# A change to a kernel

A Trainium2 kernel in Tile. Each change is traced through the code before it is run; then its result is given, and at the end why.

## The inputs

From the reference program:

~~~python
D_MODEL = 1024
BATCH = 1
SEQ = 512
DEPTH = 2
N_MIXERS = 3
POOL_WINDOWS = (2, 4, 8, 16)
POOL_GROUPS = len(POOL_WINDOWS)
POOL_GROUP_DIM = D_MODEL // POOL_GROUPS
SGU_CHUNK = 128
SGU_WIDTH = D_MODEL
SGU_HEAD_DIM = 128
SGU_HEADS = SGU_WIDTH // SGU_HEAD_DIM
MLA_HEADS = 16
MLA_Q_LORA = 256
MLA_KV_LORA = 128
MLA_NOPE = 128
MLA_ROPE = 64
MLA_V = 128
ROPE_THETA = 10000.0
Q_BLOCK = 128
D_FF = 4 * D_MODEL
RMS_EPS = 1e-6
LN_EPS = 1e-5
MAX_POS_OFFSET = 4096
N_POOL_LAYERS = len(range(0, DEPTH, N_MIXERS))
N_SGU_LAYERS = len(range(1, DEPTH, N_MIXERS))
N_MLA_LAYERS = len(range(2, DEPTH, N_MIXERS))
kernel_name = 'hybrid_pool_sgu_mla_decoder'
~~~

The reference program's inputs, by name, type and shape:

~~~text
x: float32 [1, 512, 1024]
c: float32 [1, 1024]
positions: int32 [1, 512]
ada_w: float32 [2, 1024, 6144]
ada_b: float32 [2, 6144]
norm_mix_g: float32 [2, 1024]
norm_mlp_g: float32 [2, 1024]
pool_w: float32 [1, 4, 256, 256]
pool_scale: float32 [1, 1024]
sgu_w_in: float32 [1, 1024, 2048]
sgu_ln_g: float32 [1, 1024]
sgu_ln_b: float32 [1, 1024]
sgu_w_s: float32 [1, 8, 128, 128]
sgu_b_s: float32 [1, 8, 128]
sgu_w_out: float32 [1, 1024, 1024]
mla_w_dq_dkv: float32 [0, 1024, 448]
mla_q_norm_g: float32 [0, 256]
mla_kv_norm_g: float32 [0, 128]
mla_w_uq: float32 [0, 256, 3072]
mla_w_ukv: float32 [0, 128, 4096]
mla_w_o: float32 [0, 2048, 1024]
mlp_w1: float32 [2, 1024, 4096]
mlp_w2: float32 [2, 4096, 1024]
final_g: float32 [1024]
~~~

## The kernel

This version passes the check below. Parts that the changes do not touch are left out, as marked.

~~~python
from contextlib import ExitStack
import concourse.bass as bass
import concourse.tile as tile
from concourse import mybir
from concourse._compat import with_exitstack
F32 = mybir.dt.float32
F32R = mybir.dt.float32r
AF = mybir.ActivationFunctionType
ALU = mybir.AluOpType
PSUM = bass.MemoryType.PSUM
PE = mybir.EngineType.PE
P = 128
D = 1024
S = 512
KD = D // P
NT = S // P
HEADS = 8
RMS_EPS = 1e-6
LN_EPS = 1e-5
SWEEP = 7
# ... lines 21 to 26 stand in the diff
    return 24 * n + 2 * k
def c_sh(n, k):
    return 24 * n + 2 * k + 1
def c_g(n, k):
    return 24 * n + 16 + k
LOADS = """
    x m20 ag2 m22 m21 m23 gt11 pw2 gt10 m12 m10 m13 m11 m33 ag0 m01 pw1 m02 m00 m03 m32 m30 ag3 pw0 m31
    n11 pw3 raw0 n00 n21 n01 raw1
"""
# ... lines 36 to 42 left out
GM = [0, 2, 3]
GT = [1]
BUSY = {"rowc": 10, "gm2": 7, "win2": 3, "gm3": 2, "rb": 2, "sweep": 4}
EARLY = 2
@with_exitstack
def decoder_kernel(ctx: ExitStack, tc: tile.TileContext, xtok, vecs, rows, fgrow, ada0, adag, ada1, pool_w, w1s, w1f, w1b, w2, w_v, w_u, w_o, wsT, lnp, bs, out):
    nc = tc.nc
    V, A, G, T = nc.vector, nc.scalar, nc.gpsimd, nc.tensor
    ctx.enter_context(tc.manual_schedule(engines={PE}))
    big = ctx.enter_context(tc.tile_pool(name="big", bufs=1))
    w4 = ctx.enter_context(tc.tile_pool(name="w4", bufs=3))
    wts = ctx.enter_context(tc.tile_pool(name="wts", bufs=5))
    cp = ctx.enter_context(tc.tile_pool(name="cp", bufs=1))
    sm = ctx.enter_context(tc.tile_pool(name="sm", bufs=3))
    ps = ctx.enter_context(tc.tile_pool(name="ps", bufs=4, space=PSUM))
    xz = ctx.enter_context(tc.tile_pool(name="xz", bufs=4, space=PSUM))
    ALL = slice(None)
    tok = [slice(P * t, P * t + P) for t in range(NT)]
    def shift(pool, words):
        if words % LINE:
            pool.tile([P, words % LINE], F32, name="shift", tag=f"shift{len(shifts)}", bufs=1)
            shifts.append(words)
# ... lines 65 to 67 left out
    def bank(name, pool=None):
        pool = pool or ps
        return pool.tile([P, S], F32, name=name, tag="mm" if pool is ps else "xz")
# ... lines 71 to 75 left out
    G.memset(mhalf, -0.5)
    ident = cp.tile([P, P], F32, name="ident")
    G.memset(ident, 0.0)
    G.affine_select(out=ident, in_=ident, compare_op=ALU.not_equal, fill=1.0, base=0, pattern=[[-1, P]], channel_multiplier=1)
# ... lines 80 to 82 left out
    def slot(tag, shape, name, dt=F32):
        pool = big if tag in ("P0", "P1", "P2", "P3", "R0", "R1", "R2", "S6", "S7") else late[0]
        return pool.tile(shape, dt, name=name, tag=tag)
    def hparts(tags):
        return [slot(t, [P, 2, 2, S], "hb", F32R) for t in tags]
    h_ = hparts(["P0", "P1", "P2", "P3"])
    x_ = [slot(f"R{h}", [P, 2, D], f"x{h}") for h in range(2)]
    slot("R2", [P, 8, 256], "pad")
    h32 = [slot(f"S{6 + j}", [P, 4, S], "h32") for j in range(2)]
    cb = big.tile([P, D], F32, name="cb", tag="cb")
    gb = big.tile([P, D], F32, name="gb", tag="gb")
    shift(big, 16)
    def X(t):
        return x_[t // 2][:, t % 2]
    def H(k, c):
        return h_[k // 2][:, 0, k % 2, c], h_[k // 2][:, 1, k % 2, c]
    def H2(k, c):
        return h_[k // 2][:, 0, :, c], h_[k // 2][:, 1, :, c]
# ... lines 101 to 108 stand in the diff
        return wts.tile([P, D], dt, name=tag, tag=tag)
    def wpair():
        return wtile("wh"), wtile("wl")
    def split(r, n=1):
        h, l = wpair()
        for q in range(n):
            c = slice(D // n * q, D // n * (q + 1))
            A.activation(h[:, c], r[:, c], AF.Copy)
            V.tensor_tensor(l[:, c], r[:, c], f32(h[:, c]), ALU.subtract)
        return h, l
    def cut(hl_, *ix):
        return hl_[0][ix], hl_[1][ix]
    def mm3(o, w, m, first, last, two={}, **kw):
        (wh, wl), (mh, ml) = w, m
        for q, (a, b) in enumerate(((wl, mh), (wh, ml), (wh, mh))):
            at = two.get(q)
            for c in (slice(0, at), slice(at, None)) if at else (ALL,):
                T.matmul(o[:, c], a, b[:, c], start=first and q == 0 and not c.start, stop=last and q == 2 and c.stop is None, **kw)
    def finish_mods(i, b, pm):
        V.tensor_tensor(mods[i][:, 2 * b : 2 * b + 2], pm, vec[:, V_ADAB + 48 * i + 2 * b : V_ADAB + 48 * i + 2 * b + 2], ALU.add)
        n, q = divmod(b, 12)
        if q < 8:
            g0 = (V_MIX, V_MLP)[n] + 8 * i + q
            V.scalar_tensor_tensor(scl[i][n][:, q : q + 1], mod(i, 2 * b), 1.0, vec[:, g0 : g0 + 1], ALU.add, ALU.mult)
    pmv = {}
    def ada_tile(i, t, src, get):
        r = get()
        nc.sync.dma_start(r, src)
        b, j = divmod(t, 2)
        if j == 0:
            pmv[i, b] = sm.tile([P, 2], F32, name="pmv", tag="pmv")
        V.scalar_tensor_tensor(r, r, 1.0, cb, ALU.mult, ALU.mult, accum_out=pmv[i, b][:, j : j + 1])
        if j == 1:
            finish_mods(i, b, pmv.pop((i, b)))
    def get4():
        return w4.tile([P, D], F32, name="ada", tag="w4")
    def ada_pair(i, b, src, tag):
        r = slot(tag, [P, 2, D], "ada")
        nc.sync.dma_start(r, src.rearrange("q p c -> p q c"))
        pm = sm.tile([P, 2], F32, name="pmv", tag="pmv")
        for j in range(2):
            V.scalar_tensor_tensor(r[:, j], r[:, j], 1.0, cb, ALU.mult, ALU.mult, accum_out=pm[:, j : j + 1])
        finish_mods(i, b, pm)
    dram = ctx.enter_context(tc.tile_pool(name="dram", bufs=1, space=bass.MemoryType.DRAM))
    def spread_cols(cols, name):
        po = bank("pb")[0:KD, 0:P]
        T.transpose(po, cols, ident)
        r = sm.tile([KD, P], F32, name="line", tag="line", bufs=1)
        A.activation(r, po, AF.Copy)
        line = dram.tile([KD, P], F32, name=name)
        G.dma_start(line, r)
        G.dma_start(gb, line.rearrange("(o k) p -> o (k p)", o=1).to_broadcast([P, D]))
    xd = {}
    def spill(h):
        xd[h] = dram.tile([P, 2, D], F32, name=f"xd{h}")
        G.dma_start(xd[h], x_[h])
    def reload(h, tag):
        x_[h] = slot(tag, [P, 2, D], f"x{h}")
        nc.sync.dma_start(x_[h], xd[h])
    def power(v, n):
        r = sm.tile([P, n], F32, name="rr", tag=f"rr{n}")
        G.tensor_tensor(r, v, mhalf[:, 0:n], ALU.pow)
        return r
    def rsqrt(src, mul, eps, n):
        v = sm.tile([P, n], F32, name="rv", tag=f"rv{n}")
        V.tensor_scalar(v, src, mul, eps, ALU.mult, ALU.add)
        return power(v, n)
    with (
        tc.tile_pool(name="st", bufs=1) as st,
        tc.tile_pool(name="st2", bufs=2) as st2,
        tc.manual_schedule(engines={mybir.EngineType.DVE, mybir.EngineType.Activation, mybir.EngineType.SP}),
    ):
# ... lines 181 to 185 left out
        for g in range(4):
            G.memset(band[:, :, g], 1.0 / (2 << g))
        m = band.rearrange("p n g w -> p (n g) w")
        G.affine_select(out=m, in_=m, compare_op=ALU.is_ge, fill=0.0, base=0, pattern=[[0, 8], [1, W]], channel_multiplier=-1)
        for g in range(4):
            m = band[:, :, g]
            G.affine_select(out=m, in_=m, compare_op=ALU.is_ge, fill=0.0, base=(2 << g) - 1, pattern=[[0, 2], [-1, W]], channel_multiplier=1)
# ... lines 193 to 195 left out
        def edges():
            for g in range(4):
                win = 2 << g
                m = band[:, 0, g, : win - 1]
                V.scalar_tensor_tensor(m, edge[:, : win - 1], float(win), m, ALU.mult, ALU.mult)
            m = band.rearrange("p n g w -> p (n g) w")[:, :, 0:P]
            V.tensor_tensor(m, m, ident.unsqueeze(1).to_broadcast([P, 8, P]), ALU.subtract)
        ss = cp.tile([P, NT], F32, name="ss")
        sqs = {e: st.tile([P, D], F32, name=f"sq{j}") for j, e in enumerate((V, A))}
        def squares(out, t, c, on):
            j = sqs[on][:, 0 : c.stop - c.start]
            if on is A:
                A.activation(j, X(t)[:, c], AF.Square, scale=D**-0.5, accum_out=out)
            else:
                V.scalar_tensor_tensor(j, X(t)[:, c], 1.0 / D, X(t)[:, c], ALU.mult, ALU.mult, accum_out=out)
        ca = st.tile([P, KD], F32, name="ca")
        A.activation(ca, vec[:, V_C : V_C + KD], AF.Silu)
        cab = st.tile([P, KD, P], F32, name="cab")
        psb = st.tile([P, D], F32, name="psb")
        def busy(name, o, what=None):
            what = cab.rearrange("p k c -> p (k c)") if what is None else what
            n = min(256, what.shape[-1])
            for _ in range(BUSY.get(name, 0)):
                T.matmul(o[:, 0:n], ones, what[:, 0:n], start=True, stop=True)
        def spread_row(o, r, f):
            for n in range(2):
                pc = bank("pc")
                if (r, n) == (0, 0):
                    busy("rowc", pc, ones)
                T.matmul(pc, ones[32 * r : 32 * r + 1, :], row[32 * r : 32 * r + 1, S * n : S * n + S], start=True, stop=True)
# ... lines 226 to 236 left out
        tiles, taken, nslot = {}, {tag: [] for tag in ("w4", "wh", "wl")}, [0]
        queue = LOADS.split()
        pw = st.tile([P, KD, 256], F32, name="pw")
        def places(name):
            kind = name.rstrip("0123456789")
# ... lines 242 to 244 left out
        def load(name):
            kind, d = name.rstrip("0123456789"), [int(c) for c in name if c.isdigit()]
            for j, (pool, tag) in enumerate(places(name)):
                r = pool.tile([P, D], F32, name="ada", tag=tag) if pool is w4 else wtile(tag, F32)
                src = {"ag": lambda g: adag[GM.index(g), j], "m": lambda g, q: ada0[4 * g + q], "gt": lambda g, q: ada0[32 + 2 * GT.index(g) + q], "n": lambda k, q: ada0[16 + 2 * k + q]}[kind]
# ... lines 250 to 287 left out
        def gm(g):
            po = pgs[g] = bank("pg", xz)[:, 0:256]
# ... lines 290 to 312 left out
        def windows(g):
            for k in (2 * g, 2 * g + 1):
                po = pqs[k] = bank("pq")
# ... lines 316 to 324 left out
        def product(g):
            for h in range(2):
                po = pos[g, h] = bank("po", xz).rearrange("p (t c) -> p t c", t=2)
# ... lines 328 to 334 left out
        def add(g, h):
            c = slice(256 * g, 256 * g + 256)
            V.tensor_tensor(x_[h][:, :, c], x_[h][:, :, c], pos.pop((g, h)), ALU.add)
# ... lines 338 to 347 left out
        def turned(g):
            for k in (2 * g, 2 * g + 1):
                A.activation(xf(k), pxs.pop(k), AF.Copy)
# ... lines 351 to 356 left out
        def n_fin(k):
            for q in range(2):
                c, b = c_sc(1, k) + q, V_ADAB + c_sc(1, k) + q
                A.activation(mod(0, c), pm2[k][:, q : q + 1], AF.Identity, bias=vec[:, b : b + 1])
            g = vec[:, V_MLP + k : V_MLP + k + 1]
            A.activation(scl[0][1][:, k : k + 1], mod(0, c_sc(1, k)), AF.Identity, scale=g, bias=g)
        def sweep_load(k):
            r = st2.tile([P, D], F32, name="raw", tag="raw")
            nc.sync.dma_start(r[:, 0 : P * SWEEP], w1s[k])
            wk[k] = [r[:, 0 : P * SWEEP]]
        def sweep_hi(k):
            wk[k] += [t[:, 0 : P * SWEEP] for t in wpair()]
            A.activation(wk[k][1], wk[k][0], AF.Copy)
        def sweep_lo(k):
            V.tensor_tensor(wk[k][2], wk[k][0], f32(wk[k][1]), ALU.subtract)
# ... lines 372 to 374 left out
        def sum3():
            V.tensor_reduce(s3, ssg[:, :, 0:3], mybir.AxisListType.X, ALU.add)
            V.tensor_scalar(s3, s3, RMS_EPS, None, ALU.add)
        def tot():
            V.tensor_tensor(s3, s3, ssg[:, :, 3], ALU.add)
            rt.append(power(s3, NT))
        def spread_norms():
            rbs.append(bank("rb", xz))
            busy("rb", rbs[0])
            for t in range(NT):
                r = rt[1][:, t : t + 1]
                if t % 2:
                    V.tensor_scalar(diag[:, t], ident, r, None, ALU.mult)
                else:
                    A.activation(diag[:, t], ident, AF.Copy, scale=r)
                T.matmul(rbs[0][:, tok[t]], ones, diag[:, t], start=True, stop=True)
        def norm_hi(k):
            t = xf(k)
            V.scalar_tensor_tensor(t, t, scl[0][1][:, k : k + 1], rbs[0], ALU.mult, ALU.mult)
            A.activation(H(k, ALL)[0], t, AF.Identity, bias=mod(0, c_sh(1, k)))
        def norm_lo(k):
            h, l = H(k, ALL)
            V.scalar_tensor_tensor(l, xf(k), mod(0, c_sh(1, k)), f32(h), ALU.add, ALU.subtract)
        def norm_out(k):
            A.activation(xf(k), xf(k), AF.Identity, bias=mod(0, c_sh(1, k)))
        work = dict(
            rowc=lambda: spread_row(cb, 0, AF.Silu),
            rowp=lambda: spread_row(psb, 2, AF.Copy),
            cab=lambda: V.tensor_copy(cab, ca.unsqueeze(2).to_broadcast([P, KD, P])),
            sq=lambda t, on=A: squares(ss[:, t : t + 1], t, slice(0, D), on),
            sm=sums_of, rms=rms, edge=edges, bandr=bands, m=m, n=n_, nf=n_fin, fin=fin, gm=gm, gt=gt, gc=gc, bc=bc, we=we,
            win=windows, pd=pooled, pr=product, ad=add, tn=turn, td=turned, s=lambda _: sum3(), tot=tot,
# ... lines 407 to 409 left out
        for op in WORK.split():
            on_v, op = op.endswith("V"), op.rstrip("V")
            kind, d = op.rstrip("0123456789"), [int(c) for c in op if c.isdigit()]
            work[kind](*d, *([V] if on_v else []))
            loads()
        sweep = [bank("po", xz) for _ in range(SWEEP - 4)] + [bank("po") for _ in range(4)]
        busy("sweep", sweep[0])
        for k in range(KD):
            norm_hi(k)
            if k + 1 < KD:
                queue += [n for n in (f"n{k + 1}0", f"raw{k + 1}", f"n{k + 1}1") if n not in LOADS]
# ... lines 421 to 435 left out
            (xh, xl), (wh, wl) = H(k, ALL), wk[k][1:]
            fs = [slice(P * f, P * f + P) for f in range(SWEEP)]
            for f in range(EARLY):
                T.matmul(sweep[f], wl[:, fs[f]], xh, start=(k == 0), stop=False)
                T.matmul(sweep[f], wh[:, fs[f]], xh, start=False, stop=False)
            for f in range(EARLY):
                T.matmul(sweep[f], wh[:, fs[f]], xl, start=False, stop=(k == KD - 1))
            for f in range(EARLY, SWEEP):
                mm3(sweep[f], ((wh[:, fs[f]], wl[:, fs[f]])), (xh, xl), k == 0, k == KD - 1)
    late.append(ctx.enter_context(tc.tile_pool(name="late", bufs=1)))
    shift(late[0], PAD)
    ORDER = (1, 5, 6, 3, 7, 2, 4)
    IN_X = (1, 6, 7, 4)
    CHAIN = {5: (0, 1), 6: (1, 1), 4: (1, 0)}
    TAKES = {1: (0, 0), 2: (0, 0), 6: (0, 1), 3: (0, 1), 5: (1, 1), 7: (1, 1), 4: (1, 0)}
    first, half = slice(0, 256), slice(256, 512)
    def minus(o, p, q):
        V.tensor_tensor(o, p, q, ALU.subtract)
    def parts(o, a):
        A.activation(o[0], a, AF.Copy)
        V.tensor_tensor(o[1], a, f32(o[0]), ALU.subtract)
    class Sums:
        def __init__(self):
            self.of = {1: lambda k: H(k, first), 2: lambda k: H(4 + k, first), 4: lambda k: H(4 + k, half), 7: lambda k: H(k, half)}
        def step(self, n):
            def a(r, j):
                return h32[j][:, :, 256 * r : 256 * r + 256]
            def operand(m, tag):
                t = slot(tag, [P, 2, 4, 256], "as", F32R)
# ... lines 465 to 483 stand in the diff
        TS = ["T0", "T2", "T1", "R2"]
        gs, ys, asums = {}, {}, Sums()
        def G_(c, r, j):
            at = c // 2, r, j
            if at not in gs:
                gs[at] = slot(GS[4 * at[0] + 2 * r + j], [P, 2, 4, 256], "g")
            return gs[at][:, c % 2]
        def y(t, dh):
            if t // 2 not in ys:
                ys[t // 2] = slot(YS[t // 2], [P, 2, D], "y")
            return ys[t // 2][:, t % 2, S * dh : S * dh + S]
        def square(t):
            A.activation(t, t, AF.Square)
# ... lines 497 to 504 stand in the diff
            return split(raw4(w1f[u - SWEEP]))
        def f_run(u, w):
            po = bank("po")
            wv = w[0].rearrange("p (k c) -> p k c", k=KD), w[1].rearrange("p (k c) -> p k c", k=KD)
# ... lines 509 to 524 stand in the diff
            c, j, m = u
            def b(r, n):
                return blk(c, j, r, n)
            def add(o, r, n):
                G.dma_start(o, w1b[i, 2 * c + j, r, n], accum_op=ALU.add)
            t = b(0, 0)
            if m in (5, 6):
                V.tensor_tensor(t, t, b(*CHAIN[m]), ALU.add)
            if m == 5:
                add(b(0, 1), 1, 1)
            wb = b(1, 1) if m == 3 else b(1, 0) if m == 2 else b(0, 1) if m == 7 else t
            w = split(wb)
            if m == 6:
                add(t, *CHAIN[4])
            for at in more.get(u, ()):
                blk(*at)
            return w
        XS, ZS = {}, {}
        def s_run(u, w):
            c, j, m = u
# ... lines 545 to 551 stand in the diff
                for k in range(4):
# ... lines 553 to 581 stand in the diff
                return G_(c, r, j)
            a = {1: q(0, 0), 5: q(1, 0), 6: q(1, 0), 3: q(0, 0), 7: q(1, 0), 2: q(0, 1), 4: q(1, 1)}[m]
            if m == 5:
                minus(a, a, q(1, 1))
            elif m == 6:
                minus(a, a, q(0, 0))
            elif m == 3:
                V.tensor_tensor(a, q(0, 1), q(1, 0), ALU.add)
            elif m == 7:
                V.scalar_tensor_tensor(a, a, -1.0, q(1, 1), ALU.mult, ALU.subtract)
            o = slot(f"R{c % 2}", [P, 2, 4, 2, P], "o", F32R)
            parts((o[:, 0].rearrange("p a h t -> p a (h t)"), o[:, 1].rearrange("p a h t -> p a (h t)")), a)
            if m == 1 and c not in ts:
# ... lines 595 to 610 stand in the diff
        XB, ZB = {}, {}
        def p_run(u, ready):
            c, m = u
            o, w = ready
            banks = XB if m in IN_X else ZB
            start, stop = c == 0 and m in (1, 5, 2), c == 3 and m in (4, 3, 2)
            if start:
                for hf in range(2):
                    banks[hf] = bank("pm", ps if m == 2 else xz)
            end = m == 4 and c == 3
            for n in range(8):
                p, hf = (n % 4, n // 4) if end else (n // 2, n % 2)
                wv = cut(w[p // 2], ALL, slice(S * (p % 2), S * (p % 2) + S))
                if (end and i and hf):
                    continue
                mm3(banks[hf], cut(o, ALL, p, hf), wv, start and p == 0, stop and p == 3, skip_group_check=True)
                if end and p == 3 and hf == 0:
                    final(2, 0, 0, S, banks[0], None)
            if end:
                if i == 0:
                    final(3, 0, 0, S, banks[1], None)
                else:
                    for n in range(2):
                        cs = slice(256 * n, 256 * n + 256)
                        for p in range(4):
                            wv = cut(w[p // 2], ALL, slice(S * (p % 2) + cs.start, S * (p % 2) + cs.stop))
                            mm3(banks[1][:, cs], cut(o, ALL, p, 1), wv, False, p == 3, skip_group_check=True)
                        final(3, 0, cs.start, 256, banks[1][:, cs], None)
                return
            if c < 3:
                return
            r, dh = TAKES[m]
            for hf in range(2):
# ... lines 644 to 678 stand in the diff
                continue
            if kind == "x":
                u()
                continue
            x = real.index(n)
            s = 0
            for m in real[x:]:
                s += items[units[m][0]]
                if s > 5 and m != n:
# ... lines 688 to 697 stand in the diff
        tmp = sm.tile([P, S], F32, name="tmp", tag="tmp")[:, 0:n]
        xt = X(t)[:, c0 : c0 + n]
        if y is not None:
            V.tensor_tensor(y, y, src, ALU.add)
        V.tensor_tensor(tmp, src if y is None else y, gb[:, c0 : c0 + n], ALU.mult)
        V.tensor_tensor(xt, xt, tmp, ALU.add)
        if t not in sums:
            sums[t] = sm.tile([P, 4], F32, name="sums", tag=f"sums{t}", bufs=1), []
        s, cs = sums[t]
        A.activation(tmp, xt, AF.Square, scale=D**-0.5, accum_out=s[:, len(cs) : len(cs) + 1])
        cs.append(c0)
        if len(cs) == 2:
            V.tensor_scalar(s[:, 3:4], s[:, 0:1], s[:, 1:2], RMS_EPS, ALU.add, ALU.add)
        elif len(cs) == 3:
            V.tensor_tensor(s[:, 3:4], s[:, 3:4], s[:, 2:3], ALU.add)
    def rms(t):
        return power(sums.pop(t)[0][:, 3:4], 1)
    def normed(hf, i, n):
        xs = []
        x2 = slot(f"R{hf}", [P, 2, D], "xs") if n else None
        for r in range(2):
            t = x2[:, r] if n else w4.tile([P, D], F32, name="xs", tag="w4")
            A.activation(t, X(2 * hf + r), AF.Copy, scale=rms(2 * hf + r))
            xs.append(t)
        c = slice(256 * hf, 256 * hf + 256)
        if (i, n, hf) == (1, 0, 0):
            h_[:] = hparts(["S0", "S1", "S2", "S3"])
        if (i, n, hf) == (1, 1, 0):
            h32[:] = [slot(f"P{j}", [P, 4, S], "h32") for j in range(2)]
            h_[:] = hparts(["S0", "S1", "S2", "S3"])
        for k in range(0, KD, 2):
            px = bank("px")
            for q in range(2):
                for r in range(2):
                    T.transpose(px[:, 256 * q + P * r : 256 * q + P * r + P], xs[r][:, P * (k + q) : P * (k + q) + P], ident)
            tt = h32[k // 4][:, k % 4 : k % 4 + 2, c] if i and n else sm.tile([P, 2, 256], F32, name="tt", tag="tmp")
            for q in range(2):
                a, b = scl[i][n][:, k + q : k + q + 1], mod(i, c_sh(n, k + q))
                if q:
# ... lines 737 to 748 stand in the diff
    def spread(i, name):
        return lambda: spread_cols(mods[i][:, c_g(1, 0) : c_g(1, 0) + KD], name)
# ... lines 751 to 781 stand in the diff
        for hf in range(2):
            ts = (2 * hf, 2 * hf + 1)
            pos = {t: bank("po", xz) for t in ts}
            for k in range(KD):
                for t in ts:
                    mm3(pos[t], H(k, tok[t]), wv(k), k == 0, k == KD - 1)
                if k == LATE and (ch, hf) == (0, 0):
                    normed(1, 1, 0)
            for t in ts:
                A.activation(vt[t][:, ch], pos[t], AF.Gelu)
    for t in range(NT):
        v = vt[t]
        stt = sm.tile([P, 2, V.BN_STATS_DIM], F32, name="stt", tag="stt")
        for ch in range(2):
            V.bn_stats(stt[:, ch, :], v[:, ch])
        ag = sm.tile([P, V.BN_AGGR_DIM], F32, name="ag", tag="ag")
        V.bn_aggr(ag, stt)
# ... lines 799 to 807 stand in the diff
    ex[0:0] = [lambda q=q: ada_tile(1, q, ada1[8 + q], get4) for q in range(16, 24)]
    def do_u(n):
        for q in range(n, min(n + 3, KD)):
            if q not in wu:
                if q % 2 == 0:
                    ur[q // 2] = slot(("R1", "R2")[q // 2 % 2], [P, 2, D], "ur")
                    nc.sync.dma_start(ur[q // 2], w_u[q : q + 2].rearrange("q p c -> p q c"))
                wu[q] = split(ur[q // 2][:, q % 2])
        po = bank("po")
# ... lines 817 to 823 stand in the diff
                ex.pop(0)()
    def do_mix(hd):
# ... lines 826 to 834 stand in the diff
        h, l = gt2[hd // 2][:, hd % 2, 0], gt2[hd // 2][:, hd % 2, 1]
        A.activation(h, u[hd], AF.Copy)
        V.tensor_tensor(l, u[hd], f32(h), ALU.subtract)
        gt[hd] = h, l
    for op in "u0 u1 u2 u3 m0 u4 m1 m2 u5 m3 m4 u6 m5 u7 m6 m7".split():
        (do_u if op[0] == "u" else do_mix)(int(op[1]))
    for dh in range(2):
        wo = blocks(w_o[dh])
        early = 6 if dh == 0 else KD
        pos = {}
        for t, ks in ((0, range(early)), (1, range(early)), (0, range(early, KD)), (1, range(early, KD)), (2, range(KD)), (3, range(KD))):
            if t not in pos:
                pos[t] = bank("po", xz)
            for k in ks:
                mm3(pos[t], cut(gt[k], ALL, tok[t]), wo(k), k == 0, k == KD - 1)
            if KD - 1 in ks:
                gated(t, S * dh, S, pos[t])
                if ex:
                    ex.pop(0)()
                if dh == 1 and t == 2:
# ... lines 855 to 857 left out
    def load_fg():
        fgb.append(big.tile([P, D], F32, name="fgb", tag="cb"))
        nc.sync.dma_start(fgb[0], fgrow.rearrange("(o a) -> o a", o=1).to_broadcast([P, D]))
    def out_rows(t):
        r = rms(t)
        for j in range(2):
            c = slice(S * j, S * j + S)
            V.scalar_tensor_tensor(X(t)[:, c], X(t)[:, c], r, fgb[0][:, c], ALU.mult, ALU.mult)
            nc.sync.dma_start(out[t, :, j], X(t)[:, c])
    done = []
    def last1(t, dh, c0, n, src, y):
        gated(t, S * dh + c0, n, src, y)
        done.append(t)
# ... lines 871 to 874 left out
        xt = X(t)
        if done.count(t) == 1:
            V.tensor_tensor(xt[:, S:D], xt[:, S:D], fgb[0][:, S:D], ALU.mult)
        elif done.count(t) == 2:
            V.tensor_tensor(xt[:, 0:256], xt[:, 0:256], fgb[0][:, 0:256], ALU.mult)
        else:
            r = rms(t)
            A.activation(xt[:, S:D], xt[:, S:D], AF.Copy, scale=r)
            nc.scalar.dma_start(out[t, :, 1], xt[:, S:D])
# ... lines 884 to 903 stand in the diff
        sh, sc, g = (8 * (3 * n + m) for m in range(3))
        for k in range(KD):
            tiles += [sc + k, sh + k]
        tiles += [g + k for k in range(KD)]
    return tiles
def _lay_out(inp):
    import numpy as np
    def f(name):
        return np.asarray(inp[name], dtype=np.float32)
    def cols(v):
        return v.reshape(-1, P).T
    def fmajor(w, ct):
        return w.reshape(KD, P, -1, ct).transpose(2, 1, 0, 3).reshape(-1, P, KD * ct)
    def halves(w):
        return w.reshape(4, 2, P, 2, S).transpose(3, 0, 2, 1, 4)
    order = _ada_columns()
    d = {}
    d["xtok"] = f("x")[0].reshape(NT, P, D)
    adab = f("ada_b").reshape(2, 48, P)[:, order]
# ... lines 923 to 925 left out
    aw = f("ada_w").reshape(2, D, 48, P)[:, :, order]
# ... lines 927 to 929 left out
    d["ada1"] = np.concatenate([v0[40:48], aw[1].transpose(1, 2, 0)])
    d["pool_w"] = f("pool_w")[0].reshape(8, P, 256).transpose(1, 0, 2)
    w1 = f("mlp_w1")
    d["w1s"] = w1[0].reshape(KD, P, -1)[:, :, 0 : P * SWEEP]
    d["w1f"] = fmajor(w1[0][:, P * SWEEP : D], P)
    d["w1b"] = w1.reshape(2, 2, 4, P, 8, 2, 256).transpose(0, 4, 1, 5, 3, 2, 6).reshape(2, 8, 2, 2, P, D)
    w2 = f("mlp_w2").reshape(2, 4, 2, 4, P, 2, S)
    d["w2"] = w2.transpose(0, 1, 2, 5, 4, 3, 6)
# ... lines 938 to 941 left out
    d["wsT"] = f("sgu_w_s")[0].transpose(2, 0, 1)
    d["lnp"] = np.concatenate([f("sgu_ln_g")[0], f("sgu_ln_b")[0]])
    d["bs"] = f("sgu_b_s")[0].reshape(-1)
    return {k: np.ascontiguousarray(v) for k, v in d.items()}
def kernel(**inputs):
# ... lines 947 to 950 left out
    for name, a in _lay_out(inputs).items():
        arrays[f"in_{name}"] = a
        args.append(nc.dram_tensor(f"in_{name}", a.shape, mybir.dt.from_np(a.dtype), kind="ExternalInput").ap())
    args.append(nc.dram_tensor("out_0", (4, P, 2, S), F32, kind="ExternalOutput").ap())
# ... lines 955 to 958 left out
    return o.reshape(1, S, D)
~~~

## The check

Each version is built for the chip and then run in the instruction-level simulator with its race detector on. The run must end, and the outputs must be finite and agree with the reference within bounds. A version can fail by a data race, a semaphore race, a deadlock, NaN or inf, wrong values, a read of memory that it has not written, or a refusal by the build. The simulator fills memory that was never written with NaN and refuses most reads of bytes that still belong to an earlier tile. Tile gives a tile its slot at its first write; tiles of one tag take their slots in the order in which the code first writes them, while other ready work may be reordered; a deadlock over slots is found when the kernel is built.

## Change 1, to the kernel above

~~~diff
--- before.py
+++ after.py
@@ -21,6 +21,8 @@
 LATE = 5
 PAD = 112
 BLK = 3
+EX = 6
+EXW, EXE = 8, 2.2
 LINE = 128
 V_C, V_ADAB, V_MIX, V_MLP, V_N = 0, 8, 104, 120, 136
 def c_sc(n, k):
@@ -101,8 +103,8 @@
     shift(sm, 64)
     def mod(i, c):
         return mods[i][:, c : c + 1]
-    def raw4(src):
-        r = w4.tile([P, D], F32, name="raw", tag="w4")
+    def raw4(src, name="raw"):
+        r = w4.tile([P, D], F32, name=name, tag="w4")
         nc.sync.dma_start(r, src)
         return r
     def wtile(tag, dt=F32R):
@@ -465,19 +467,19 @@
                 self.of[m] = lambda k: (t[:, 0, k], t[:, 1, k])
                 return t[:, 0], t[:, 1]
             if n == 0:
-                minus(a(1, 1), a(1, 0), a(1, 1))
-                parts(operand(5, "R2"), a(1, 1))
+                minus(a(1, 0), a(1, 0), a(1, 1))
+                parts(operand(5, "R2"), a(1, 0))
             elif n == 1:
-                minus(a(1, 1), a(1, 1), a(0, 0))
-                parts(operand(6, "R0"), a(1, 1))
+                minus(a(1, 0), a(1, 0), a(0, 0))
+                parts(operand(6, "R0"), a(1, 0))
             elif n == 2:
-                minus(a(0, 0), a(0, 0), a(1, 0))
-                V.tensor_tensor(a(1, 1), a(1, 1), a(0, 1), ALU.add)
-                parts(operand(3, "R1"), a(1, 1))
+                V.tensor_tensor(a(0, 1), a(0, 1), a(1, 0), ALU.add)
+                V.scalar_tensor_tensor(a(1, 0), a(1, 0), -1.0, a(1, 1), ALU.mult, ALU.subtract)
+                parts(operand(3, "R1"), a(0, 1))
             else:
                 for k in (0, 2):
-                    parts(H2(k, half), a(0, 0)[:, k : k + 2])
-    def mlp(i, extra, units, final):
+                    parts(H2(k, half), a(1, 0)[:, k : k + 2])
+    def mlp(i, extra, wait, every, units, final):
         GS = ["S0", "S1", "S4", "S5", "S2", "S3", "S6", "S7"] if i == 0 else ["S4", "S5", "S6", "S7", "P2", "P0", "P3", "P1"]
         YS = ["P0", "P1"] if i == 0 else ["S0", "S1"]
         XT = ["P2", "P3"] if i == 0 else ["S2", "S3"]
@@ -497,8 +499,12 @@
         def put(f, po):
             c, q = divmod(f, 8)
             j, p = divmod(q, 4)
-            for r in range(2):
-                A.activation(G_(c, r, j)[:, p], po[:, 256 * r : 256 * r + 256], AF.Relu)
+            with tc.high_priority():
+                for r in range(2):
+                    A.activation(G_(c, r, j)[:, p], po[:, 256 * r : 256 * r + 256], AF.Relu)
+        def squares(f):
+            c, q = divmod(f, 8)
+            j, p = divmod(q, 4)
             for r in range(2):
                 square(G_(c, r, j)[:, p])
         def f_prep(u):
@@ -509,16 +515,15 @@
             for k in range(KD):
                 mm3(po, cut(wv, ALL, k), H(k, ALL), k == 0, k == KD - 1)
             put(u, po)
+            squares(u)
         blks = {}
+        def chain(c):
+            for q in range(2):
+                t = blks[c, q, 0, 0] = slot(f"T{c % 2}{q}", [P, D], f"ch{c}{q}q")
+                nc.sync.dma_start(t, w1b[i, 2 * c + q, 0, 0])
         def blk(c, j, r, n):
             if (c, j, r, n) not in blks:
-                if (r, n) == (0, 0):
-                    t = slot(f"T{c % 2}", [P, 2, D], "ch")
-                    nc.sync.dma_start(t, w1b[i, 2 * c : 2 * c + 2, 0, 0].rearrange("q p c -> p q c"))
-                    for q in range(2):
-                        blks[c, q, 0, 0] = t[:, q]
-                else:
-                    blks[c, j, r, n] = raw4(w1b[i, 2 * c + j, r, n])
+                blks[c, j, r, n] = raw4(w1b[i, 2 * c + j, r, n], f"raw{c}{j}{r}{n}q")
             return blks[c, j, r, n]
         more = {}
         def s_prep(u):
@@ -545,7 +550,7 @@
             banks = XS if m in IN_X else ZS
             start, stop = m in (1, 5, 2), m in (4, 3, 2)
             if start:
-                banks[c, j] = bank("po", xz if m in IN_X else ps)
+                banks[c, j] = bank(f"b{c}{j}{m}q", xz if m in IN_X else ps)
             po = banks[c, j].rearrange("p (a t) -> p a t", a=2)
             wv = w[0].rearrange("p (k c) -> p k c", k=4), w[1].rearrange("p (k c) -> p k c", k=4)
             for f in range(2):
@@ -553,29 +558,37 @@
                     mm3(po[:, f], cut(wv, ALL, k, slice(P * f, P * f + P)), asums.of[m](k), start and f + k == 0, stop and f + k == 4, skip_group_check=True)
             r, n = TAKES[m]
             t = G_(c, r, j)[:, 2 * n : 2 * n + 2]
-            if m == 1:
-                A.activation(t, po, AF.Copy)
-                firsts.add((c, j))
-                return
-            if m in (6, 5):
-                A.activation(t, po, AF.Copy)
-                return
-            if m == 2:
-                V.tensor_tensor(t, t, po, ALU.add)
-            elif m == 3:
-                V.tensor_tensor(t, po, t, ALU.subtract)
-            elif m == 7:
-                V.tensor_tensor(t, t, po, ALU.subtract)
-            A.activation(t, po if m == 4 else t, AF.Relu)
-            square(t)
-        firsts = set()
+            with tc.high_priority():
+                if m in (1, 6, 5):
+                    A.activation(t, po, AF.Copy)
+                elif m == 2:
+                    V.tensor_tensor(t, t, po, ALU.add)
+                elif m == 3:
+                    V.tensor_tensor(t, po, t, ALU.subtract)
+                elif m == 7:
+                    V.tensor_tensor(t, t, po, ALU.subtract)
+                else:
+                    A.activation(t, po, AF.Relu)
+            if m in (2, 3, 7):
+                A.activation(t, t, AF.Relu)
+            if m in (2, 3, 7, 4):
+                square(t)
         ts, b2 = {}, {}
         def t_load(c):
-            ts[c] = slot(TS[c], [P, 4, S], "bt")
-            nc.sync.dma_start(ts[c], w2[i, c, 0, 0])
+            if c == 3:
+                t = slot("R2", [P, 2, D], "bt")
+                ts[c] = [t[:, q] for q in range(2)]
+            else:
+                ts[c] = [slot(f"{TS[c]}{q}", [P, D], "bt") for q in range(2)]
+            for q in range(2):
+                nc.sync.dma_start(ts[c][q], piece(c, 0, 0, q))
+        def piece(c, r, n, q):
+            return w2[i, c, r, n][:, 2 * q : 2 * q + 2].rearrange("p a b -> p (a b)")
         def b_load(c):
-            b2[c] = slot(XT[c % 2], [P, 4, S], "b")
-            nc.sync.dma_start(b2[c], w2[i, c, 1, 1])
+            t = slot(XT[c % 2], [P, 2, D], "b")
+            b2[c] = [t[:, q] for q in range(2)]
+            for q in range(2):
+                nc.sync.dma_start(b2[c][q], piece(c, 1, 1, q))
         def p_prep(u):
             c, m = u
             def q(r, j):
@@ -595,16 +608,13 @@
                 t_load(c)
             if m == 3 and c not in b2:
                 b_load(c)
-            if m == 2:
-                w = [split(raw4(w2[i, c, 1, 0][:, 2 * k : 2 * k + 2].rearrange("p a b -> p (a b)"))) for k in range(2)]
-            else:
-                wb = b2[c] if m in (3, 7) else ts[c]
-                w = [split(wb[:, 2 * k : 2 * k + 2].rearrange("p a b -> p (a b)")) for k in range(2)]
-            nxt = {1: 5, 5: 6, 6: 4}.get(m)
-            if nxt:
-                G.dma_start(ts[c], w2[i, c, *CHAIN[nxt]], accum_op=ALU.add)
-            if m == 3:
-                G.dma_start(b2[c], w2[i, c, 0, 1], accum_op=ALU.add)
+            nxt = {1: CHAIN[5], 5: CHAIN[6], 6: CHAIN[4], 3: (0, 1)}.get(m)
+            w = []
+            for q in range(2):
+                r = raw4(piece(c, 1, 0, q)) if m == 2 else (b2 if m in (3, 7) else ts)[c][q]
+                w.append(split(r))
+                if nxt:
+                    G.dma_start(r, piece(c, *nxt, q), accum_op=ALU.add)
             if m == 7 and c + 2 < 4:
                 b_load(c + 2)
             return (o[:, 0], o[:, 1]), w
@@ -644,35 +654,30 @@
                 t = 2 * r + hf
                 yt = y(t, dh)
                 if m in (1, 5, 6):
-                    A.activation(yt, banks[hf], AF.Copy, scale=-1.0 if m == 6 else 1.0)
+                    with tc.high_priority():
+                        A.activation(yt, banks[hf], AF.Copy, scale=-1.0 if m == 6 else 1.0)
                 elif m in (3, 7):
-                    V.tensor_tensor(yt, yt, banks[hf], ALU.subtract if m == 7 else ALU.add)
+                    with tc.high_priority():
+                        V.tensor_tensor(yt, yt, banks[hf], ALU.subtract if m == 7 else ALU.add)
                 else:
                     final(t, dh, 0, S, banks[hf], yt)
         def sum_up(t, dh):
             final(t, dh, 0, S, y(t, dh), None)
         run_ = {"f": f_run, "s": s_run, "p": p_run}
         prep = {"f": f_prep, "s": s_prep, "p": p_prep}
-        calls = dict(sum=sum_up, tl=t_load, a=asums.step, put=put, xl=lambda h: reload(h, XT[h]))
+        calls = dict(sum=sum_up, tl=t_load, bl=b_load, cl=chain, a=asums.step, put=put, sq=squares, xl=lambda h: reload(h, XT[h]))
         items = {"f": 1, "s": 1, "p": 2}
         ss_ = [u for k, u in units if k == "s"]
-        order = []
-        for c, j, m in ss_:
-            for at in {1: [(c, j, 0, 0)], 2: [(c, j, 1, 0)], 5: [(c, j, 0, 1)], 6: [(c, j, 1, 1)], 3: [(c, j, 1, 1)], 7: [], 4: []}[m]:
-                if at not in order:
-                    order.append(at)
         need = {}
         for n, (c, j, m) in enumerate(ss_):
-            for at in {1: [(c, j, 0, 0)], 2: [(c, j, 1, 0)], 5: [(c, j, 0, 1)], 6: [(c, j, 1, 1)]}.get(m, []):
+            for at in {2: [(c, j, 1, 0)], 5: [(c, j, 0, 1)], 6: [(c, j, 1, 1)]}.get(m, []):
                 need.setdefault(at, n)
         for at, n in need.items():
             if n >= BLK:
                 more.setdefault(ss_[n - BLK], []).append(at)
         real = [n for n, (k, u) in enumerate(units) if k in prep]
         ready = {}
-        extra = list(extra)
-        pace, at = max(0.4, len(extra) / max(1, 0.9 * len([1 for k, u in units if k == "s"]))), 0
-        done_s = 0
+        extra, n_s, total = list(extra), 0, len(extra)
         for n, (kind, u) in enumerate(units):
             if kind in calls:
                 calls[kind](*u)
@@ -688,10 +693,10 @@
                     break
                 if m not in ready:
                     ready[m] = prep[units[m][0]](units[m][1])
-            while at < len(extra) and at < pace * (done_s + 1):
-                extra[at]()
-                at += 1
-            done_s += 1
+            if kind == "s":
+                n_s += 1
+                while extra and n_s >= wait + every * (total - len(extra)):
+                    extra.pop(0)()
             run_[kind](u, ready[n])
     sums = {}
     def gated(t, c0, n, src, y=None):
@@ -737,12 +742,14 @@
                     A.activation(tt[:, q], px[:, 256:512], AF.Identity, bias=b, scale=a)
                 else:
                     V.tensor_scalar(tt[:, q], px[:, 0:256], a, b, ALU.mult, ALU.add)
-            parts(H2(k, c), tt)
+            if (i, n, hf) != (1, 1, 1):
+                parts(H2(k, c), tt)
     def s_units(c, j, ms=ORDER):
         return [("s", (c, j, m)) for m in ms]
     def p_units():
         us = [("p", (c, m)) for m in (1, 5, 6) for c in range(4)]
-        us += [("p", u) for u in ((0, 3), (1, 3), (0, 7), (2, 3), (1, 7), (3, 3), (2, 7), (3, 7))]
+        us += [("p", u) for u in ((0, 3), (1, 3), (0, 7), (1, 7), (2, 3), (3, 3), (2, 7), (3, 7))]
+        after(us, ("p", (1, 5)), ("bl", (0,)), ("bl", (1,)))
         us += [("p", (0, 2)), ("xl", (0,)), ("xl", (1,)), ("p", (1, 2)), ("sum", (0, 1)), ("sum", (1, 1)), ("p", (2, 2)), ("p", (3, 2))]
         us += [("p", (0, 4)), ("sum", (2, 1)), ("sum", (3, 1)), ("p", (1, 4)), ("p", (2, 4)), ("p", (3, 4))]
         return us
@@ -751,31 +758,36 @@
     def after(us, at, *what):
         n = us.index(at) + 1
         us[n:n] = what
-    ex = [lambda q=q: ada_pair(0, 20 + q, ada1[2 * q : 2 * q + 2], "T2") for q in range(4)]
-    ex += [lambda q=q: ada_pair(1, q, ada1[8 + 2 * q : 10 + 2 * q], "T2") for q in range(8)]
-    us = [("put", (f, sweep[f])) for f in range(SWEEP)] + [("f", 7), ("a", (0,))]
-    us += s_units(1, 0, (1, 2)) + [("a", (1,))] + s_units(1, 1, (1, 2)) + [("a", (2,))] + s_units(1, 0, (5, 6)) + [("a", (3,))]
-    us += s_units(1, 0, (3, 7, 4)) + s_units(1, 1, (5, 6, 3, 7, 4))
-    for c in (2, 3):
-        for j in range(2):
-            us += s_units(c, j)
+    def ada_slot(t):
+        return lambda: slot(f"T2{t % 2}", [P, D], "ada")
+    ex = [lambda q=q: ada_tile(0, 40 + q, ada1[q], ada_slot(q)) for q in range(8)]
+    ex += [lambda q=q: ada_tile(1, q, ada1[8 + q], ada_slot(q)) for q in range(EX)]
+    us = [("cl", (1,)), ("cl", (2,))] + [("put", (f, sweep[f])) for f in (3, 0, 1, 2, 4, 5, 6)] + [("f", 7), ("a", (0,))]
+    us += s_units(1, 0, (1, 2)) + [("a", (1,)), ("sq", (0,)), ("sq", (1,))] + s_units(1, 1, (1, 2)) + [("a", (2,)), ("sq", (2,)), ("sq", (3,))] + s_units(1, 0, (5, 6)) + [("a", (3,)), ("sq", (4,)), ("sq", (5,)), ("sq", (6,))]
+    us += s_units(1, 0, (3, 7)) + s_units(1, 1, (5,)) + s_units(1, 0, (4,)) + s_units(1, 1, (6, 3, 7)) + s_units(2, 0, (1,)) + s_units(1, 1, (4,)) + [("cl", (3,))]
+    us += s_units(2, 0, ORDER[1:]) + s_units(2, 1) + s_units(3, 0) + s_units(3, 1)
     after(us, ("s", (2, 1, 2)), ("x", spread(0, "gain0")))
     after(us, ("s", (3, 1, 3)), ("tl", (0,)))
     us += p_units()
     after(us, ("p", (1, 4)), ("x", lambda: normed(0, 1, 0)))
-    mlp(0, ex, us, lambda t, dh, c0, n, src, y: gated(t, S * dh + c0, n, src, y))
+    at = us.index(("p", (1, 5)))
+    for q in range(EX, 16):
+        us.insert(at + 1, ("x", lambda q=q: ada_tile(1, q, ada1[8 + q], get4)))
+        at += 2
+    mlp(0, ex, EXW, EXE, us, lambda t, dh, c0, n, src, y: gated(t, S * dh + c0, n, src, y))
     def blocks(src):
         w = [split(raw4(src[q].rearrange("p a b -> p (a b)"))) for q in range(4)]
         return lambda k: cut(w[k // 2], ALL, slice(S * (k % 2), S * (k % 2) + S))
     v2 = [slot(f"P{r}", [P, 2, D], "v") for r in range(2)]
     vt = [v2[t // 2][:, t % 2].rearrange("p (a b) -> p a b", a=2) for t in range(NT)]
-    lnt = slot("T0", [P, 2, D], "lnt")
-    wb = slot("T1", [P, 2, HEADS, P], "wsbs")
-    nc.sync.dma_start(lnt, lnp.rearrange("(o a b) -> o a b", o=1, a=2).to_broadcast([P, 2, D]))
-    nc.sync.dma_start(wb[:, 0], wsT)
-    nc.sync.dma_start(wb[:, 1], bs.rearrange("(o a b) -> o a b", o=1, a=HEADS).to_broadcast([P, HEADS, P]))
+    lnt = [slot(f"T0{n}", [P, D], "lnt") for n in range(2)]
+    wb = [slot(f"T1{n}", [P, HEADS, P], "wsbs") for n in range(2)]
+    for n in range(2):
+        nc.sync.dma_start(lnt[n], lnp[D * n : D * n + D].rearrange("(o a) -> o a", o=1).to_broadcast([P, D]))
+    nc.sync.dma_start(wb[0], wsT)
+    nc.sync.dma_start(wb[1], bs.rearrange("(o a b) -> o a b", o=1, a=HEADS).to_broadcast([P, HEADS, P]))
     G.affine_select(
-        out=wb[:, 0], in_=wb[:, 0], compare_op=ALU.is_ge, fill=0.0, base=0, pattern=[[0, HEADS], [1, P]], channel_multiplier=-1
+        out=wb[0], in_=wb[0], compare_op=ALU.is_ge, fill=0.0, base=0, pattern=[[0, HEADS], [1, P]], channel_multiplier=-1
     )
     for ch in range(2):
         wv = blocks(w_v[ch])
@@ -799,9 +811,9 @@
         r = rsqrt(ag[:, 1:2], 1.0, LN_EPS, 1)
         V.tensor_scalar(v, v, ag[:, 0:1], r, ALU.subtract, ALU.mult)
         for n, op in ((0, ALU.mult), (1, ALU.add)):
-            V.tensor_tensor(v, v, lnt[:, n].rearrange("p (a b) -> p a b", a=2), op)
+            V.tensor_tensor(v, v, lnt[n].rearrange("p (a b) -> p a b", a=2), op)
     u, gt, wu = {}, {}, {}
-    u4 = [slot(tag, [P, 4, S], "u") for tag in ("T2", "R0")]
+    u4 = [slot(f"T2{n}", [P, 2, S], "u") for n in range(2)] + [slot("R0", [P, 4, S], "u")]
     ur, gt2 = {}, {}
     ex = [lambda: spread_cols(mods[1][:, c_g(0, 0) : c_g(0, 0) + KD], "gainm")]
     ex += [lambda q=q: ada_tile(1, q, ada1[8 + q], get4) for q in range(24, 40)]
@@ -817,7 +829,7 @@
         wv = wu[n][0].rearrange("p (k c) -> p k c", k=KD), wu[n][1].rearrange("p (k c) -> p k c", k=KD)
         for k in range(KD):
             mm3(po, cut(wv, ALL, k), H(k, ALL), k == 0, k == KD - 1)
-        u[n] = u4[n // 4][:, n % 4]
+        u[n] = u4[n // 2][:, n % 2] if n < 4 else u4[2][:, n - 4]
         A.activation(u[n], po, AF.Gelu)
         for _ in range(3):
             if ex:
@@ -826,9 +838,9 @@
         po = bank("po", xz)
         ch, c0 = hd // 4, P * (hd % 4)
         for t in range(NT):
-            T.matmul(po[:, tok[t]], vt[t][:, ch, c0 : c0 + P], wb[:, 0, hd], start=True, stop=True)
+            T.matmul(po[:, tok[t]], vt[t][:, ch, c0 : c0 + P], wb[0][:, hd], start=True, stop=True)
         p4 = po.rearrange("p (a b) -> p a b", a=4)
-        V.tensor_tensor(p4, p4, wb[:, 1, hd, :].unsqueeze(1).to_broadcast([P, 4, P]), ALU.add)
+        V.tensor_tensor(p4, p4, wb[1][:, hd, :].unsqueeze(1).to_broadcast([P, 4, P]), ALU.add)
         V.tensor_tensor(u[hd], po, u[hd], ALU.mult)
         if hd % 2 == 0:
             gt2[hd // 2] = slot(f"S{4 + hd // 2}", [P, 2, 2, S], "gt", F32R)
@@ -884,20 +896,25 @@
             V.scalar_tensor_tensor(xt[:, 256:S], xt[:, 256:S], r, fgb[0][:, 256:S], ALU.mult, ALU.mult)
             V.tensor_scalar(xt[:, 0:256], xt[:, 0:256], r, None, ALU.mult)
             nc.sync.dma_start(out[t, :, 0], xt[:, 0:S])
-    ex = [lambda q=q: ada_pair(1, 20 + q, ada1[48 + 2 * q : 50 + 2 * q], "T2") for q in range(4)]
+    ex = [lambda q=q: ada_tile(1, 40 + q, ada1[48 + q], ada_slot(q)) for q in range(8)]
+    def h_late():
+        for k in (4, 6):
+            parts(H2(k, slice(256, 512)), h32[1][:, k - 4 : k - 2, 256:512])
     def second():
         normed(1, 1, 1)
         spill(1)
-    us = s_units(0, 0, (1, 2)) + s_units(0, 1, (1,)) + [("x", second)] + s_units(0, 1, (2,)) + s_units(1, 0, (1, 2)) + [("a", (n,)) for n in range(4)]
-    us += s_units(0, 0, (5, 6, 3, 7, 4)) + s_units(0, 1, (5, 6, 3, 7, 4)) + s_units(1, 0, (5, 6, 3, 7, 4)) + s_units(1, 1)
-    for c in (2, 3):
-        for j in range(2):
-            us += s_units(c, j)
+    us = [("cl", (0,)), ("cl", (1,))] + s_units(0, 0, (1, 2)) + s_units(0, 1, (1,)) + [("x", second), ("a", (0,))] + s_units(0, 1, (2,)) + [("a", (1,)), ("x", h_late)] + s_units(1, 0, (1, 2)) + [("a", (2,))] + s_units(1, 1, (1, 2)) + [("a", (3,))]
+    for n, (c, j) in enumerate(((0, 0), (0, 1), (1, 0), (1, 1), (2, 0))):
+        us += s_units(c, j, (5,) if c < 2 else (1,))
+        if n:
+            us += s_units((n - 1) // 2, (n - 1) % 2, (4,)) + ([("cl", (c + 1,))] if n in (2, 4) else [])
+        us += s_units(c, j, (6, 3, 7) if c < 2 else ORDER[1:])
+    us += s_units(2, 1) + s_units(3, 0) + s_units(3, 1)
     after(us, ("s", (2, 1, 2)), ("x", spread(1, "gain1")))
     after(us, ("s", (2, 1, 4)), ("x", load_fg))
     after(us, ("s", (3, 1, 3)), ("tl", (0,)))
     us += p_units()
-    mlp(1, ex, us, last1)
+    mlp(1, ex, 24, 2, us, last1)
 def _ada_columns():
     tiles = []
     for n in range(2):
~~~

### Trace

1. Hunks, in order.
- Constants: adds `EX`, `EXW`, `EXE`.
- `raw4`: takes a tile name.
- `Sums.step`: the in-place halves of `h32` change.
- `put`: its squares move to `squares`; `tc.high_priority()` appears.
- `chain`: loads T-tag tiles per (c, q), and `blk` keeps the rest in "w4".
- `s_run`: regrouped evacuation, new bank names.
- `t_load`, `b_load`, `p_prep`: half pieces, tags "T00" to "T21".
- `mlp`: new pacing of extras.
- `normed`: skips `parts` for (1,1,1).
- Unit lists: new orders; `ada_tile` replaces `ada_pair`.
- SGU: `lnt`, `wb`, `u4` split by half; `h_late` added.

2. Does `Sums` still give the same operands? Let Arj be token half r, K half j.
- Step 0 leaves a10 = A10−A11, which is operand 5.
- Step 1 leaves A10−A11−A00, operand 6.
- Step 2 gives a01 = A01+A10−A11−A00, operand 3. Then a10·(−1)−A11 = A00−A10.
- Step 3 splits that into H(0..3, half), operand 7.

The earlier formulas give identical values. `a(1, 1)` is now never overwritten.

3. In layer 1 `if (i, n, hf) != (1, 1, 1)` leaves the second half of H unwritten. Who writes it?
- `of[4]` reads H(4..7, half). `h_late` writes it for k = 4 and 6, two k each, from `h32[1][:, k - 4 : k - 2, 256:512]`, shape [P,2,256].
- That source is a(1,1), intact by step 2. `normed(1, 1, 1)` writes it in `second`, earlier in the list.
- `of[7]` is written by step 3, placed after (1,1,2) and before s(0,0,7).

All 8 k are covered before a read. In layer 0 the sweep norms write H whole, and step 3 follows f7, the last user of the old H(0..3, half).

4. Can "w4" (3 slots) lock up? The `BLK` = 3 prefetches were run by hand.
- Layer 0 order is (10,1),(10,2),(11,1),(11,2),(10,5),(10,6),(10,3),(10,7),(11,5),(10,4),(11,6),(11,3),(11,7),(20,1),(11,4).
- Tiles come as (11,10) at prep 0, (10,10) at 1, (10,01) at 1, (10,11) at 2, (11,01) at 5, (11,11) at 7.
- The fourth reuses the slot of (10,10), split at prep 1. The fifth follows the split of (11,10) at prep 3. The sixth follows (10,11), last read at prep 6.
- In steady state (20,01), (20,11) and (20,10) are exactly three. The next is requested at prep 33 in layer 1's numbering, after (20,01) ended at 32.
- Layer 1: at prep 6 the live tiles are (11,10), (00,01), (00,11); at 9 they are (00,01), (00,11), (01,01); at 14 they are (01,01), (01,11), (10,01); at 19 again three.

No tile waits for a slot whose last reader depends on that tile.

5. Does a chain tile get replaced too soon, or missed? `blk` falls back to `raw4` for (c,j,0,0) if `chain(c)` has not run.
- Layer 0 calls `cl` 1 and 2 first. `cl` 3 comes after s(1,1,4), and the preps for (3,0) come about a dozen units later.
- `cl` 3 takes T10/T11, whose c = 1 tiles are last touched in the preps of (1,0,4) and (1,1,4), already traced.
- Layer 1: `cl` 2 follows (0,1,4), nine units before (2,0,1), beyond the five-item lookahead. `cl` 3 follows (1,1,4).

Within each (c,j) the order stays 1, 5, 6, then 4, so `add(t, *CHAIN[4])` precedes the split for 4.

6. PSUM: layer 1 opens four m = 1 banks in "xz" (bufs=4): (0,0), (0,1), (1,0), (1,1). Does a fifth arrive while all four are held?
- The next is (2,0,1), after 4 of (0,0), (0,1) and (1,0). Only (1,1) is then live.
- `second` takes its "px" banks from `ps`, and the gain spread takes "pb" from `ps`.
- Earlier `pos` banks are evacuated by `gated`, with no dependence on later PE work.

In layer 0 at most two or three are live at once. `ZS` entries of 2 and 5 do not overlap: 2 comes before 5, or after 3. Four is exactly enough.

7. Extras against readers of `mods`.
- Layer 0 has 8 + 6 tiles. The eighth runs at n_s ≥ 8 + 2.2·7 = 23.4, so 24. `spread(0, "gain0")` follows (2,1,2), the 27th s unit. The fourteenth needs 36.6, so 37 of 42.
- Tiles 6 to 15 of layer 1 go in after p(1,5), alternating with units by `at += 2`, long before `normed(0, 1, 0)` after p(1,4).
- Layer 1: the last extra is at 24 + 2·7 = 38. `gain1` follows unit 41, and `load_fg`, which reuses "cb", follows unit 42.

Every column is written first, and T20/T21 are free for `t_load(1)`.

8. Squares: `sq` is called for 0..6, f7 squares in `f_run`, and s units square after 2, 3, 7 and 4. Each G column is squared once before any p unit, and the Relu/copy sequence keeps the old arithmetic.

9. Second-matmul weights: `piece` selects two of four 512-wide blocks, merging to [P, 1024].
- `nxt` maps 1, 5, 6 to the chain blocks and 3 to (0,1), as before. Accumulating DMAs stay on `G`, as the Trainium skill's DMA page requires (SWDGE only).
- That page also says an accumulate must not overlap another access to its bytes. Here each accumulate follows the split reading the same tile, and the next split follows it; Tile tracks those dependencies.
- `bl` 0 and 1 come after p(1,5), when h in the `XT` tags has no reader left. `b_load(2)` follows the split for (0,7), `b_load(3)` that for (1,7), and p(2,3) and p(3,3) come later in the new order. The reloads into `XT` come after p(0,2), once (2,7) and (3,7) are split.
- `t_load(3)` takes R2, whose operand 5 is last read at s(3,1,5).

10. SGU shapes: `lnp` has 2·1024 values, so each half fills [P, 1024]. `wb[0][:, hd]` is [P,128]. `u4[n // 2][:, n % 2]` for n < 4 and `u4[2][:, n - 4]` cover eight. T-tag bytes stay 2 × 4096 per former 8192 tile. `firsts` has no printed reader left. The body of `tc.high_priority()` is not shown; the verdict does not rest on it.

11. Forecast: no fault follows from the printed lines. The riskiest new access is the m = 4 read of H(4..7, second half) in layer 1, closed by `parts(H2(k, slice(256, 512)), h32[1][:, k - 4 : k - 2, 256:512])` with a(1,1) left unmodified. Next is the exact fit of four "xz" banks, closed by the 4-unit of (0,0) standing before (2,0,1). The version is expected to pass, with slot deadlock the main residual risk.

Verdict before the run: it passes the check (chance of passing: 84 in 100).

### Result

The version passed the check. It also gave the right result on a Trainium2 chip.

## Why change 1 passed

A near version produced NaN or inf:

~~~text
NonfiniteError: pb_6206 has 256 nan elements, 25%
~~~

From that version to this one:

~~~diff
--- before.py
+++ after.py
@@ -468,16 +468,16 @@
                 return t[:, 0], t[:, 1]
             if n == 0:
-                minus(a(1, 1), a(1, 0), a(1, 1))
-                parts(operand(5, "R2"), a(1, 1))
+                minus(a(1, 0), a(1, 0), a(1, 1))
+                parts(operand(5, "R2"), a(1, 0))
             elif n == 1:
-                minus(a(1, 1), a(1, 1), a(0, 0))
-                parts(operand(6, "R0"), a(1, 1))
+                minus(a(1, 0), a(1, 0), a(0, 0))
+                parts(operand(6, "R0"), a(1, 0))
             elif n == 2:
-                minus(a(0, 0), a(0, 0), a(1, 0))
-                V.tensor_tensor(a(1, 1), a(1, 1), a(0, 1), ALU.add)
-                parts(operand(3, "R1"), a(1, 1))
+                V.tensor_tensor(a(0, 1), a(0, 1), a(1, 0), ALU.add)
+                V.scalar_tensor_tensor(a(1, 0), a(1, 0), -1.0, a(1, 1), ALU.mult, ALU.subtract)
+                parts(operand(3, "R1"), a(0, 1))
             else:
                 for k in (0, 2):
-                    parts(H2(k, half), a(0, 0)[:, k : k + 2])
+                    parts(H2(k, half), a(1, 0)[:, k : k + 2])
     def mlp(i, extra, wait, every, units, final):
         GS = ["S0", "S1", "S4", "S5", "S2", "S3", "S6", "S7"] if i == 0 else ["S4", "S5", "S6", "S7", "P2", "P0", "P3", "P1"]
@@ -915,5 +915,5 @@
     after(us, ("s", (3, 1, 3)), ("tl", (0,)))
     us += p_units()
-    mlp(1, ex, 30, 2, us, last1)
+    mlp(1, ex, 24, 2, us, last1)
 def _ada_columns():
     tiles = []
~~~

The easiest place to break is the pacing of the extras in layer 1. Eight `ada_tile` calls fill gain columns 40 to 47, and `finish_mods` writes a pair only after its second tile. `spread(1, "gain1")` transposes those columns after s unit (2,1,2), the 41st.

The code's rule, `n_s >= wait + every * (total - len(extra))`, releases the tiles at 24, 26 and so on to 38 under `mlp(1, ex, 24, 2, us, last1)`, so all four pairs stand before the read.

The near version differs in two places. Its `Sums.step` overwrote a(1, 1) in steps 0 and 1, before `h_late` reads it; that makes H(4..7, half) wrong but finite, and it does not reach `pb`, which reads only `mods`. The near version also passed 30 to `mlp`. Its tiles were due at 30, 32, 34, 36, 38, 40, 42 and 44, so six, or three pairs, had run by unit 41. The transpose was traced with no earlier writer for the last two columns, and never-written memory is NaN. The `pb` view is 8 by 128: two rows are 256 of 1024 elements, the 25% in the message. That two-column match makes the cause firm, although the message names no source. Layer 0 is not the origin: its eighth tile falls at unit 24, before the read at unit 27, in both versions.

The trace in hindsight. The forecast was right. Step 7 decided it: it sets the last extra, 24 + 2·7 = 38, against `gain1` after unit 41, and the recount agrees. The "identical values" of step 2 holds in exact arithmetic, since −a10 − A11 can round differently from A00 − A10. Step 11 ranked the late H read and the four "xz" banks above this pacing. The near version had the late H read broken too, by the overwritten a(1, 1), but the message reports the pacing. The pass settles the residual doubt over slot deadlock, raised in steps 4 and 11, and the body of `tc.high_priority()`, which is not printed and on which nothing rested.

To carry over. Where a change paces optional work by a counter, work out the release count of the last item and compare it with the position of the first reader of what it writes, in each layer.
